# Transformer layer with stick-breaking and differential attention and routed experts

A Trainium2 kernel in Tile, and a series of changes to it. Each change is traced through the code, then its result is given.

For each pair of heads the kernel projects the normalised input to keys, queries and values, splitting operands into a high and a low part so that TensorE sums several products in PSUM. `sb_row_items` or `df_row_items` then fill rows of attention weights in SBUF, `turn_rows` transposes them in 128 by 128 blocks, and `value` sums them against V in one PSUM bank that is evacuated into `ot`. After the output projection and the routing, `Moe.run` walks 64 slices, four for each of 16 experts, and weaves the down products of slice i-2 between the gate and up products of slice i. Further phases handle tokens beyond an expert's capacity and write the gated final output. Tiles of one tag share a fixed number of slots, and tracked dependencies between accesses of a tile order the engines.

## The inputs

The reference program's inputs, by name, type and shape:

~~~text
x: float32 [1, 1024, 1024]
p: float32 [1, 1, 1024, 256]
g_mix: float32 [1, 1024]
w_in: float32 [1, 1024, 3072]
lambda_q1: float32 [1, 64]
lambda_k1: float32 [1, 64]
lambda_q2: float32 [1, 64]
lambda_k2: float32 [1, 64]
g_sb_out: float32 [1, 512]
g_df_out: float32 [1, 128]
w_out: float32 [1, 1024, 1024]
g_ffn: float32 [1, 1024]
w_router_group: float32 [1, 1024, 4]
b_router_group: float32 [1, 4]
w_router_expert: float32 [1, 1024, 16]
b_router_expert: float32 [1, 16]
w_expert_gate: float32 [1, 16, 1024, 512]
w_expert_up: float32 [1, 16, 1024, 512]
w_expert_down: float32 [1, 16, 512, 1024]
g_ple: float32 [1, 1024]
w_ple_gate: float32 [1, 1024, 1024]
w_ple_proj: float32 [1, 256, 1024]
g_final: float32 [1024]
~~~

## The kernel

This version passes the check below. Parts that the changes do not touch are left out, as marked.

~~~python
import math
from contextlib import ExitStack
import concourse.bass as bass
import concourse.tile as tile
from concourse import mybir
FT = mybir.dt.float32
FR = mybir.dt.float32r
BF = mybir.dt.bfloat16
I32 = mybir.dt.int32
AF = mybir.ActivationFunctionType
OP = mybir.AluOpType
AX = mybir.AxisListType.X
PSUM = bass.MemoryType.PSUM
DRAM = bass.MemoryType.DRAM
D = 1024
S = 1024
NB = S // 128
NC = D // 128
EPS = 1e-6
NEG = -1e30
NE = 16
FE = 512
CAP = 192
TURN = (0, 1, 2, 11, 3, 4, 12, 5, 6, 13, 7, 8, 14, 9, 10, 15)
REST = [(64, 64, 64, 48, 48, 32, 32, 32, 32, 16, 16, 0, 0, 0, 0, 0)[x] for x in TURN]
GROUPS = [[TURN.index(x) for x in g] for g in ((0,), (1, 2), (3, 4), (5, 6), (7, 8), (9, 10))]
PLE0, KEPT = 5, 5
def bcast(ap, n):
    return bass.AP(tensor=ap.tensor, offset=ap.offset, ap=[[0, 128], [1, n]])
class Ctx:
    pass
def scatter(k, out, idx, src, before):
    i = k.nc.gpsimd.indirect_dma_start(out=out, out_offset=bass.IndirectOffsetOnAxis(ap=idx, axis=0),
                                       in_=src, in_offset=None)
    for o in before:
        k.tc.declare_no_dep(i.ins, o.ins, reason="other rows")
    before.append(i)
def split(nc, hi, lo, src, eng=None):
    nc.scalar.activation(hi, src, AF.Copy)
    (eng or nc.vector).tensor_tensor(lo, src, hi.bitcast(FT), OP.subtract)
def rstd_steps(nc, pool, ss, n, shape, tag):
    v = pool.tile(shape, FT, name="rs_v", tag=tag + "v")
    i = pool.tile(shape, I32, name="rs_i", tag=tag + "i")
    y = pool.tile(shape, FT, name="rs_y", tag=tag + "y")
    t = pool.tile(shape, FT, name="rs_t", tag=tag + "t")
# ... lines 46 to 53 left out
    def vyy():
        if one:
            nc.vector.scalar_tensor_tensor(t, y, v, y, op0=OP.mult, op1=OP.mult)
        else:
            mul(t, y, y)
            mul(t, t, v)
# ... lines 60 to 76 left out
    else:
# ... lines 78 to 80 left out
        yield
def rstd_of(nc, pool, ss, n, shape, tag):
    steps = rstd_steps(nc, pool, ss, n, shape, tag)
    y = next(steps)
    for _ in steps:
        pass
    return y
def rmsnorm_rows(nc, pool, out, x, g, junk, tag):
    ss = pool.tile([128, 1], FT, name="ss", tag=tag + "ss")
    nc.scalar.activation(junk, x, AF.Square, accum_out=ss)
    r = rstd_of(nc, pool, ss, D, [128, 1], tag)
    nc.vector.scalar_tensor_tensor(out, x, r, g, op0=OP.mult, op1=OP.mult)
    return r
def consts(k, pa):
    nc, pool = k.nc, k.cp
    k.ji = ji = pool.tile([128, 128], I32, name="ji")
    nc.gpsimd.iota(ji, pattern=[[1, 128]], base=0, channel_multiplier=-1)
    k.ident = pool.tile([128, 128], FT, name="ident")
    nc.vector.tensor_scalar(k.ident, ji, 0.0, None, op0=OP.is_equal)
    k.identb = pool.tile([128, 128], BF, name="identb")
    nc.vector.tensor_copy(k.identb, k.ident)
    k.maskb = pool.tile([128, 128], BF, name="maskb")
    nc.vector.tensor_scalar(k.maskb, ji, 0.0, NEG, op0=OP.is_ge, op1=OP.mult)
    k.ones = pool.tile([128, 1], FT, name="ones")
    nc.vector.memset(k.ones, 1.0)
def lambdas(k):
    nc, pool = k.nc, k.cp
    row = k.rows.tile([128, S], FT, name="row")
# ... lines 109 to 117 left out
    lam = pool.tile([1, 1], FT, name="lam1")
    nc.vector.scalar_tensor_tensor(lam, ls[:, 1:2], -k.lam0, ls[:, 0:1], op0=OP.add, op1=OP.subtract)
    k.neglam = pool.tile([128, 1], FT, name="neglam")
    nc.gpsimd.partition_broadcast(k.neglam, lam, channels=128)
def load_x(k, pa, b):
    k.xt[b] = pa.tile([128, D], FT, name="xt", bufs=5)
    k.nc.sync.dma_start(k.xt[b], k.x[0, b * 128:(b + 1) * 128, :])
def square(k, pa, b, ss):
    junk = pa.tile([128, D], FT, name="junk", bufs=1)
    k.nc.scalar.activation(junk, k.xt[b], AF.Square, accum_out=ss)
def gained(k, b, g):
    k.nc.gpsimd.tensor_tensor(k.ht[b], k.xt[b], g, OP.mult)
def normed(k, b, r, g, parts):
    n = D // parts
    for c in range(0, D, n):
        f = slice(c, c + n)
        k.nc.vector.scalar_tensor_tensor(k.ht[b][:, f], k.xt[b][:, f], r, g[:, f], op0=OP.mult, op1=OP.mult)
        yield
def turned(k, pp, b, c):
    ps = pp.tile([128, 4, 128], FT, name="tpa")
    for j in range(4):
        k.nc.tensor.transpose(ps[:, j, :], k.ht[b][:, (c + j) * 128:(c + j + 1) * 128], k.ident)
    return ps
def halves(k, b, c, ps):
    half, q0 = b // 4, (b % 4) * 128
    hi, lo = k.hT[half][c // 4][:, :, q0:q0 + 128], k.hT[half][2][:, c:c + 4, q0:q0 + 128]
    return (lambda: k.nc.scalar.activation(hi, ps, AF.Copy),
            lambda: k.nc.vector.tensor_tensor(lo, ps, hi.bitcast(FT), OP.subtract))
def load_raw(k, col):
    raw = k.wp.tile([128, NC, 128], FT, name="wraw", bufs=2)
    k.nc.sync.dma_start(raw, k.w_in[0, :, col:col + 128].rearrange("(c p) n -> p c n", p=128))
    return raw
def split_hi(k, raw):
    hi = k.wp.tile([128, NC, 128], FR, name="whi", bufs=2)
    k.last_hi = k.nc.scalar.activation(hi, raw, AF.Copy)
    return hi
def split_lo(k, raw, hi, eng=None):
    lo = k.wp.tile([128, NC, 128], BF, name="wlo", bufs=2)
    k.last_lo = (eng or k.nc.vector).tensor_tensor(lo, raw, hi.bitcast(FT), OP.subtract)
    return lo
def load_w(k, col, eng=None):
    raw = load_raw(k, col)
    hi = split_hi(k, raw)
    return hi, split_lo(k, raw, hi, eng)
def group_items(k, W, spans, evac):
    nc = k.nc
    items = []
    for s0, s1 in spans:
# ... lines 166 to 168 left out
        def mm(c0, s0=s0, s1=s1, half=half, o=o, n=n, st=st):
            if c0 == 0:
                st["ps"] = k.pmm.tile([128, 512], FT, name="mm", bufs=2)
            ps = st["ps"][:, :n]
            hi, lo = W()
            hT = k.hT[half][c0 // 4][:, :, o:o + n]
            hv, wv = top(k.hT[half][c0 // 4])[:, :, o:o + n], top(hi)
            for c in range(c0, c0 + 2):
                nc.tensor.matmul(ps, hi[:, c, :], hT[:, c % 4, :], start=(c == 0), stop=False)
                nc.tensor.matmul(ps, wv[:, c, :], k.hT[half][2][:, c, o:o + n], start=False, stop=False)
                nc.tensor.matmul(ps, lo[:, c, :], hv[:, c % 4, :], start=False, stop=(c == NC - 1))
            if c0 == NC - 2:
                with k.tc.high_priority(offset=k.boost):
                    evac(s0, s1, ps)
        items += [(n / 512 * 1.3, lambda c0=c0, mm=mm: mm(c0)) for c0 in range(0, NC, 2)]
    return items
HALVES = ((0, 512), (512, 1024))
QUARTERS = ((0, 256), (256, 512), (512, 768), (768, 1024))
ROWS2 = ((0, 64), (64, 128))
def evac_k(k, P):
    nc = k.nc
    def f(s0, s1, ps):
        s = slice(s0, s1)
        for i, (a, b) in enumerate(ROWS2):
            oa, ob = ROWS2[1 - i]
            nc.scalar.activation(P.K[i][a:b, s], ps[a:b], AF.Copy)
            nc.vector.tensor_tensor(P.K[i][oa:ob, s], ps[a:b], P.K[i][a:b, s].bitcast(FT), OP.subtract)
    return f
# ... lines 197 to 208 left out
def evac_v(k, P):
    nc = k.nc
    def f(s0, s1, ps):
        n = (s1 - s0) // 128
        b0 = s0 // 128
        vt = k.wk.tile([128, 512], FT, name="vt", bufs=1)
        nc.scalar.activation(vt[:, :n * 128], ps, AF.Copy)
        pt = k.pmm.tile([128, 4, 128], FT, name="mm", bufs=2)
# ... lines 217 to 228 left out
def pair(k, p):
    P = Ctx()
# ... lines 231 to 243 left out
PAIR_TILES = [f"{n}{i}" for n in ("K", "Qh", "Ql", "V") for i in range(2)]
def alloc_pair(k, P, pool):
    P.K = [pool.tile([128, S], FR, name=f"K{i}") for i in range(2)]
    P.Qh = [pool.tile([128, S], FR, name=f"Qh{i}") for i in range(2)]
    P.Ql = [pool.tile([128, S], FR, name=f"Ql{i}") for i in range(2)]
    P.V = [pool.tile([128, NB, 128], FR, name=f"V{i}") for i in range(2)]
def weights_item(k, P, i, eng=None):
    def f():
        P.W[i] = load_w(k, P.cols[i], eng)
    return (0.0, f)
def value_projection(k, P):
    g = group_items(k, lambda: P.W[2], HALVES, evac_v(k, P))
    turn = (0.45, lambda: P.turns.pop(0)())
    return g[:4] + [turn], g[4:] + [turn]
def key_query_projection(k, P):
    items = group_items(k, lambda: P.W[0], HALVES, evac_k(k, P))
    items.append(weights_item(k, P, 2))
    return items + group_items(k, lambda: P.W[1], HALVES, evac_q(k, P, P.qscale))
def chunks_of(n):
    if n <= 512:
        return [(0, n)]
    w = (n // 128 + 1) // 2 * 128
    return [(0, n - w), (n - w, n)]
def scores(k, P, c, i, c0, c1, mask):
    nc = k.nc
    z = k.pz.tile([128, 512], FT, name="z", bufs=3)
    w = c1 - c0
    wm = max(w, 256)
    q = slice(i * 128, (i + 1) * 128)
    nc.tensor.matmul(z[:, :wm], P.Qh[c][:, q], P.K[c][:, c0:c0 + wm], start=True, stop=False)
    nc.tensor.matmul(z[:, :wm], P.Ql[c][:, q], P.K[c][:, c0:c0 + wm], start=False, stop=not mask)
    if mask:
        nc.tensor.matmul(z[:, w - 128:w], k.identb, k.maskb, start=False, stop=True)
    return z[:, :w]
def turn_rows(k, pr, rows, g, W):
    nc = k.nc
    ps = k.ptp.tile([128, 2, 2, 128], FT, name="tp", bufs=2)
    hi = k.wt.tile([128, 2, 2, 128], FR, name="wth")
    lo = k.wt.tile([128, 2, 2, 128], FR, name="wtl")
    for jj in range(2):
        j = 2 * g + jj
        for ii in range(2):
            if j <= 2 * pr + ii:
                nc.tensor.transpose(ps[:, jj, ii, :], rows[ii][:, j * 128:(j + 1) * 128], k.ident)
    with k.tc.high_priority(offset=k.boost):
        if g < pr:
            split(k.nc, hi, lo, ps)
        else:
            nc.gpsimd.memset(hi[:, 1, 0, :].bitcast(FT), 0.0)
            nc.gpsimd.memset(lo[:, 1, 0, :].bitcast(FT), 0.0)
            split(nc, hi[:, 0], lo[:, 0], ps[:, 0])
            split(nc, hi[:, 1, 1, :], lo[:, 1, 1, :], ps[:, 1, 1, :])
    W[g] = hi, lo
def sb_row_items(k, P, h, i, out):
    nc = k.nc
    n = (i + 1) * 128
    items = []
    st = {}
    ch = chunks_of(n)
    for c0, c1 in reversed(ch):
        def f(c0=c0, c1=c1):
            if c1 == n:
                st["b"] = k.rows.tile([128, S], FT, name="row")
                st["k"] = k.rows.tile([128, S], FT, name="keep", bufs=2)
            beta, keep = st["b"], st["k"]
            z = scores(k, P, h, i, c0, c1, c1 == n)
            nc.scalar.activation(keep[:, c0:c1], z, AF.Sigmoid, scale=-1.0)
            nc.scalar.activation(beta[:, c0:c1], z, AF.Sigmoid)
            if c0 == 0:
                a = keep[:, :n][:, ::-1]
                nc.vector.tensor_tensor_scan(a, a, k.zeros.to_broadcast([128, n]), 1.0, op0=OP.mult, op1=OP.add)
                nc.vector.tensor_tensor(beta[:, :n - 1], beta[:, :n - 1], keep[:, 1:n], OP.mult)
                out.append(beta)
        items.append(((c1 - c0) / 512 * 0.43, f))
    return items
def df_row_items(k, P, i, out):
# ... lines 320 to 325 left out
    for c in range(2):
        st = {}
        for x, (c0, c1) in enumerate(ch):
            def f(c=c, x=x, c0=c0, c1=c1, st=st):
                if x == 0:
                    st["row"] = (k.rows.tile([128, S], FT, name="keep", bufs=2) if c
                                 else k.rows.tile([128, S], FT, name="row"))
                    st["m"] = k.wk.tile([128, 4], FT, name="dfm", bufs=6)
                row, m = st["row"], st["m"]
                z = scores(k, P, c, i, c0, c1, False)
                nc.vector.tensor_tensor_reduce(row[:, c0:c1], z, k.dist[:, off + c0:off + c1], scale=1.0,
                                               scalar=-3e38, op0=OP.add, op1=OP.max, accum_out=m[:, x:x + 1])
                if x < len(ch) - 1:
# ... lines 339 to 344 left out
                r = k.wk.tile([128, 1], FT, name="dfr", bufs=6)
# ... lines 346 to 358 left out
def attend_items(k, P):
    nc = k.nc
    units = []
    for pr in range(NB // 2):
        for h in range(1 if P.df else 2):
            rows = []
            score = []
            for ii in range(2):
                if P.df:
                    score += df_row_items(k, P, 2 * pr + ii, rows)
                else:
                    score += sb_row_items(k, P, h, 2 * pr + ii, rows)
            units.append((pr, h, rows, score))
    OT = {}
    def value_items(pr, h, rows):
        W = {}
        st = {}
        nj = 2 * pr + 2
        def turn(g):
            turn_rows(k, pr, rows, g, W)
        def value(g):
            if g == 0:
                st["po"] = k.ppv.tile([128, 256], FT, name="pv", bufs=1)
            po = st["po"]
            hi, lo = W.pop(g)
            for jj in range(2):
                j = 2 * g + jj
                wh, wl = (t[:, jj].rearrange("p a b -> p (a b)") for t in (hi, lo))
                v0, v1 = (P.V[0][:, j, :], P.V[1][:, j, :]) if P.df else (P.V[h][:, j, :], None)
                first, last = j == 0, j == nj - 1
                nc.tensor.matmul(po, v0, wh, start=first, stop=False)
                nc.tensor.matmul(po, v0, wl, start=False, stop=last and not P.df)
                if P.df:
                    nc.tensor.matmul(po, v1, wh, start=False, stop=last)
            if g < pr:
                return
            if h == 0:
                OT[pr] = k.wk.tile([128, 256], FT, name="ot", bufs=3)
            ot = OT[pr]
            with k.tc.high_priority(offset=k.boost):
                if P.df:
                    nc.scalar.activation(ot, po, AF.Copy)
                else:
                    (a, b), (oa, ob) = ROWS2[h], ROWS2[1 - h]
                    t = k.wk.tile([128, 256], FT, name="ofold", bufs=2)
                    nc.scalar.activation(t[a:b], po[oa:ob], AF.Copy)
                    nc.vector.tensor_tensor(ot[a:b], po[a:b], t[a:b], OP.add)
        np = 6 if P.df else 4
        T = [(0.43, lambda g=g: turn(g)) for g in range(pr + 1)]
        V = [(np * 0.15, lambda g=g: value(g)) for g in range(pr + 1)]
# ... lines 409 to 444 left out
def finish_o(k, ot, P, pr):
    nc = k.nc
    q = slice(pr * 256, (pr + 1) * 256)
    nc.sync.dma_start(k.oT_d[P.ch][:, q], ot)
    if P.df or P.ch:
        sq = k.wk.tile([128, 256], FT, name="sq", bufs=2)
    else:
        sq = k.sums[:, q]
    nc.scalar.activation(sq, ot, AF.Square)
    if not P.df:
        if P.ch:
            nc.gpsimd.tensor_tensor(k.sums[:, q], k.sums[:, q], sq, OP.add)
# ... lines 457 to 459 left out
    ps = k.pz.tile([128, 512], FT, name="z", bufs=3)
    for i in range(2):
        nc.tensor.matmul(ps[:, i:i + 1], sq[:, i * 128:(i + 1) * 128], k.ones, start=True, stop=True)
    nc.scalar.activation(k.ss[:, 2 * pr:2 * pr + 2, max(P.ch - 3, 0)], ps[:, 0:2], AF.Copy,
                         scale=1.0 if P.df else 0.25)
def distances(k):
    nc = k.nc
    k.dist = k.ac.tile([128, S], FT, name="sums")
    nc.gpsimd.iota(k.dist, pattern=[[1, S]], base=-(S - 128), channel_multiplier=-1,
                   allow_small_or_imprecise_dtypes=True)
    big = k.rows.tile([128, S], FT, name="row")
    nc.vector.tensor_scalar(big, k.dist, 0.0, NEG, op0=OP.is_gt, op1=OP.mult)
    nc.vector.tensor_tensor(k.dist, k.dist, big, OP.add)
def first_pair(k, P, pa, pp):
    nc = k.nc
    k.xt, k.ht = {}, {b: pa.tile([128, D], FT, name="ht", bufs=8) for b in range(NB)}
    row, g = pa.tile([1, D], FT, name="grow", bufs=1), pa.tile([128, D], FT, name="gmix", bufs=1)
# ... lines 477 to 486 left out
    ss = [pa.tile([128, 1], FT, name="ss1", bufs=8) for _ in range(NB)]
# ... lines 488 to 490 left out
    def ahead(b, n=99):
        for _, _ in zip(range(n), steps[b]):
            pass
    def scaled(b):
        if b in by_vector:
            list(normed(k, b, r[b], g, 1))
        else:
            nc.scalar.activation(k.ht[b], k.ht[b], AF.Copy, scale=r[b])
    def gain(b):
        if b not in by_vector:
            gained(k, b, g)
# ... lines 502 to 536 left out
    K, Q = ([f for _, f in group_items(k, lambda i=i: P.W[i], QUARTERS, ev[i])] for i in range(2))
    def block(b):
        ahead(b)
        scaled(b)
    def turn(b):
        for c in (0, 4):
            do[b, c] = halves(k, b, c, turned(k, pp, b, c))
    def split_up(b, c):
        for f in do[b, c]:
            f()
    def begin(b):
        square(k, pa, b, ss[b])
        gain(b)
        if b + 2 < NB:
            load_x(k, pa, b + 2)
# ... lines 552 to 570 left out
def phase_attention(k, moe, pq):
# ... lines 572 to 577 left out
    k.hT = [[hp.tile([128, 4, 512], FR, name=f"hT{h}{x}") for x in range(2)]
            + [hp.tile([128, NC, 512], BF, name=f"hT{h}2")] for h in range(2)]
    out.hp = hp
    k.wp = k.right.enter_context(tc.tile_pool(name="wp", bufs=2, side="right"))
# ... lines 582 to 585 left out
    pa = start.enter_context(tc.tile_pool(name="pa", bufs=2))
    pp = start.enter_context(tc.tile_pool(name="pap", bufs=4, space=PSUM))
    P = Ps[0]
# ... lines 589 to 593 left out
    pool = lambda name, bufs, **kw: st.enter_context(
        tc.tile_pool(name=name, bufs=bufs, reuse_waits="tile", **kw))
    k.ac = c1 = pool("ac", 1)
    k.wk = pool("wk", 2)
    k.rows = pool("rows", 4)
    k.wt = pool("wt", 3)
    qk = [pool("qk1", 1), qk0]
    k.pz = pool("pz", 3, space=PSUM)
    k.ptp = pool("ptp", 2, space=PSUM)
    k.ppv = pool("ppv", 1, space=PSUM)
    k.zeros = c1.tile([128, 1], FT, name="zeros")
    nc.gpsimd.memset(k.zeros, 0.0)
    k.sums = c1.tile([128, S], FT, name="sums")
    k.ss = c1.tile([128, NB, 5], FT, name="ss")
    for p in range(8):
        P = Ps[p]
# ... lines 610 to 613 left out
        if p == 7:
            v0, v1 = value_projection(k, P)
            wo = out_weights(k)
            with tc.issue_after(anchor[0].ins), tc.issue_after(anchor[1].ins):
                out.constants()
            run_items(items[:ends["v"]], v0, wo[:4])
            out.space(0)
            run_items(items[ends["v"]:ends[0]], v1, wo[4:])
            out.space(1)
            mid = ends[0] + 2
# ... lines 624 to 630 left out
        Q = Ps[p + 1]
# ... lines 632 to 641 left out
    k.pq = pq.enter_context(tc.tile_pool(name="pq", bufs=2, space=PSUM, reuse_waits="tile"))
    out.own_banks()
    k.ppp = k.ctx.enter_context(tc.tile_pool(name="ple", bufs=2, reuse_waits="tile"))
# ... lines 645 to 656 left out
def out_weights(k):
    nc = k.nc
    k.woh, k.wol = [], []
    def f(c):
        raw = k.wp.tile([128, D], FT, name="wraw", bufs=2)
        nc.sync.dma_start(raw, k.w_out[0, c * 128:(c + 1) * 128, :])
        k.woh.append(k.base.tile([128, D], FR, name=f"woh{c}", tag=PAIR_TILES[c]))
        k.wol.append(k.base.tile([128, D], BF, name=f"wol{c}", tag=f"wol{c}"))
# ... lines 665 to 667 left out
class OutPhase:
    def __init__(self, k):
        self.k, self.st = k, ExitStack()
        self.wk = self.pool("dwk", 2)
        k.rt = self.pool("rt", 2)
        self.O, self.X1, self.rs, self.lg = {}, {}, {}, {}
    def pool(self, name, bufs, **kw):
        return self.st.enter_context(
            self.k.tc.tile_pool(name=name, bufs=bufs, reuse_waits="tile", side="right", **kw))
    def constants(self):
        k, nc = self.k, self.k.nc
        self.gn = gn = self.wk.tile([128, NC], FT, name="gn", bufs=1)
# ... lines 680 to 686 left out
    def space(self, half):
        k, hp = self.k, self.hp
        tile = lambda t, x, n=2: hp.tile([128, n, D], t, name=f"od{half}{x}", tag=f"hT{half}{x}")
        a, b = tile(FT, 0), tile(FR, 1)
        if half:
            self.xt2 = [a[:, 0], a[:, 1]]
# ... lines 693 to 695 left out
        else:
            self.oraw = [a[:, 0], a[:, 1]]
            self.onh = [b[:, 0], b[:, 1]]
            c = tile(BF, 2, 4)
            self.onl = [c[:, 0], c[:, 1]]
            self.gf = c[:, 2:4].rearrange("p a b -> p (a b)").bitcast(FT)
            k.nc.sync.dma_start(self.gf, bcast(k.g_ffn, D))
    def bank(self, tag):
        k = self.k
        shape = [128, 512]
        if k.shared:
            return (k.pz.tile(shape, FT, name="z", bufs=3) if tag == "sm"
                    else k.ptp.tile(shape, FT, name="tp", bufs=2))
        return self.pb.tile(shape, FT, name="d" + tag, bufs=2)
    def own_banks(self):
        self.pb = self.st.enter_context(self.k.tc.tile_pool(name="db", bufs=2, space=PSUM, reuse_waits="tile"))
    def scales(self, qt):
        k, nc, wk = self.k, self.k.nc, self.wk
        self.rs[qt] = rstd_of(nc, wk, k.ss[:, 2 * qt:2 * qt + 2, :], 128, [128, 2, 5], "o")
    def normed(self, b):
# ... lines 716 to 721 left out
        nc.sync.dma_start(raw, k.oT_d[:, :, b * 128:(b + 1) * 128].rearrange("c p s -> p c s"))
        sc = lambda i: rs[:, b % 2, i:i + 1].to_broadcast([128, 128])
        bc = self.bank("t")
        nc.tensor.transpose(bc[:, 0:128], sc(0), k.ident)
# ... lines 726 to 736 left out
    def proj_items(self, b):
        k, nc = self.k, self.k.nc
        st = {}
        def mm(hf, c0):
            oh, ol = self.O[b]
            ov = top(oh)
            f = slice(hf * 512, (hf + 1) * 512)
            if hf == 0 and c0 == 0:
                self.X1[b] = xt = self.xt2[b % 2]
                nc.sync.dma_start(xt, k.x[0, b * 128:(b + 1) * 128, :])
            if c0 == 0:
                st["ps"] = k.pmm.tile([128, 512], FT, name="mm", bufs=2)
            ps, xt = st["ps"], self.X1[b]
            for c in range(c0, c0 + 2):
                nc.tensor.matmul(ps, oh[:, c, :], k.woh[c][:, f], start=(c == 0), stop=False)
                nc.tensor.matmul(ps, ov[:, c, :], k.wol[c][:, f], start=False, stop=False)
                nc.tensor.matmul(ps, ol[:, c, :], top(k.woh[c])[:, f], start=False, stop=(c == NC - 1))
            if c0 == NC - 2:
                nc.vector.tensor_tensor(xt[:, f], ps, xt[:, f], OP.add)
                if hf:
                    nc.sync.dma_start(k.x1_d[b * 128:(b + 1) * 128, :], xt)
# ... lines 758 to 772 left out
    def turn(self, b, c):
# ... lines 774 to 780 left out
        if b == NB - 1:
            if c == 0:
                self.sq = self.wk.tile([128, 2], FT, name="sq2", bufs=1)
# ... lines 784 to 805 left out
    def routes(self, b):
        route(self.k, b, *self.lg.pop(b))
def route_consts(k):
    nc = k.nc
    p = k.cp
    wr = k.rt.tile([128, NC, 20], FT, name="wrf", bufs=1)
    gc = k.rt.tile([128, NC], FT, name="gc", bufs=1)
# ... lines 813 to 817 left out
    k.wr = k.rt.tile([128, NC, 40], FR, name="wr", bufs=1)
    split(nc, k.wr[:, :, 0:20], k.wr[:, :, 20:40], wr)
    k.br = k.rt.tile([128, 20], FT, name="br", bufs=1)
    nc.sync.dma_start(k.br[:, 0:4], bcast(k.b_router_group, 4))
    nc.sync.dma_start(k.br[:, 4:20], bcast(k.b_router_expert, 16))
    k.ios = p.tile([128, CAP], BF, name="ios")
    nc.gpsimd.iota(k.ios, pattern=[[1, CAP]], base=0, channel_multiplier=0, allow_small_or_imprecise_dtypes=True)
    k.io = p.tile([128, 16], FT, name="io")
    nc.vector.tensor_copy(k.io, k.ios[:, 0:16])
    k.gpc = p.tile([128, NC], FT, name="gpc")
    with nc.allow_non_contiguous_dma(reason="gains by feature"):
        nc.sync.dma_start(k.gpc, k.g_ple[0].rearrange("(c p) -> p c", p=128))
    k.turn, k.caps = (p.tile([128, 16], FT, name=nm) for nm in ("turn", "caps"))
# ... lines 831 to 833 left out
    k.wt16 = k.rt.tile([128, 16], FT, name="wt16", bufs=1)
    nc.vector.tensor_scalar(k.wt16, k.io, -1.0, 16.0, op0=OP.mult, op1=OP.add)
    k.acum = k.rt.tile([128, 16], BF, name="acum", bufs=1)
    nc.vector.memset(k.acum, 0.0)
    k.tri = k.rt.tile([128, 128], BF, name="tri", bufs=1)
    k.onesb = k.rt.tile([128, 128], BF, name="onesb", bufs=1)
    nc.vector.tensor_scalar(k.tri, k.ji, 0.0, None, op0=OP.is_gt)
    nc.vector.memset(k.onesb, 1.0)
    k.tok = p.tile([128, 2, NB, 2], FT, name="tok")
# ... lines 843 to 846 left out
    k.it = p.tile([128, 12], FT, name="it")
    nc.gpsimd.iota(k.it, pattern=[[128, 12]], base=0, channel_multiplier=1, allow_small_or_imprecise_dtypes=True)
    k.rank = p.tile([128, 2, NB], FT, name="rank")
    k.chose = p.tile([128, 2, NB, 16], BF, name="chose")
    k.slots = p.tile([128, 2, 2, 16], FT, name="slots")
    nc.vector.memset(k.slots, 0.0)
def pick(k, sc, m, n, wts):
    nc, rt = k.nc, k.rt
    v = rt.tile([128, n], FT, name="pk_v", bufs=3)
    vm = rt.tile([128, 1], FT, name="pk_m", bufs=6)
    oh = rt.tile([128, n], FT, name="pk_o", bufs=6)
# ... lines 858 to 861 left out
def route(k, b, lg, rstd):
    nc, rt = k.nc, k.rt
    col = lambda nm: rt.tile([128, 1], FT, name=nm, bufs=2)
    L = rt.tile([128, 20], FT, name="L")
# ... lines 866 to 870 left out
    G, E = L[:, 0:4], L[:, 4:20]
# ... lines 872 to 874 left out
    eg = rt.tile([128, 4], FT, name="eg")
# ... lines 876 to 879 left out
    pen = rt.tile([128, 4], FT, name="pen")
    nc.vector.tensor_scalar(pen, og, 1.0, 1e30, op0=OP.subtract, op1=OP.mult)
    Lm = rt.tile([128, 16], FT, name="Lm")
# ... lines 883 to 887 left out
    L2 = rt.tile([128, 16], FT, name="L2")
# ... lines 889 to 898 left out
    A = rt.tile([128, 16], BF, name="A")
# ... lines 900 to 905 left out
    for i, o in enumerate((o1, o2)):
        j16 = rt.tile([128, 16], FT, name="j16")
        r = k.rank[:, i, b:b + 1]
        nc.vector.scalar_tensor_tensor(j16, rk[:, 0:16], 1.0, o, op0=OP.mult, op1=OP.mult, accum_out=r)
        row = rt.tile([128, CAP], BF, name="row", bufs=2)
        nc.vector.tensor_scalar(row, k.ios, r, None, op0=OP.is_equal)
        ids = rt.tile([128, 2, 16], BF, name="ids", bufs=2)
# ... lines 913 to 922 left out
def route_tail(k, rt):
    nc, cp = k.nc, k.cp
    tile = lambda s, nm, t=FT: rt.tile(s, t, name="cn_" + nm, bufs=1)
    over = lambda x: x[:, :, None].to_broadcast([128, 16, 16])
    along = lambda x: x[:, None, :].to_broadcast([128, 16, 16])
    M = [tile([128, 16, 16], f"m{x}") for x in range(2)]
    cnt = k.bank("sm")
    nc.tensor.matmul(cnt[:, 0:16], k.onesb, k.acum, start=True, stop=True)
    k.put = cp.tile([128, 2, NE], I32, name="put")
# ... lines 932 to 940 left out
    k.idx0 = cp.tile([128, 2], I32, name="idx0")
# ... lines 942 to 948 left out
    P = tile([128, 16, 16], "p")
    nc.vector.tensor_tensor(P, along(place), over(k.turn), OP.is_equal)
    w = tile([128, 2, NE], "w")
    for x in range(2):
# ... lines 953 to 955 left out
        if x == 0:
            k.idx = cp.tile([128, NE], I32, name="idx")
            nc.vector.tensor_scalar(k.idx, k.put[:, 0, :], S - 1, None, op0=OP.bitwise_and)
    k.idxo = cp.tile([128, len(GROUPS)], I32, name="idxo")
# ... lines 960 to 967 left out
    k.orderi = cp.tile([1, NE], I32, name="orderi")
# ... lines 969 to 972 left out
def route_rest(k, rt, n, P, M):
    nc, cp = k.nc, k.cp
    tile = lambda s, nm, t=FT: rt.tile(s, t, name="cn_" + nm, bufs=1)
# ... lines 976 to 993 left out
    k.ek = cp.tile([128, 16], FT, name="ek")
# ... lines 995 to 1000 left out
    k.sk = cp.tile([128, 16], FT, name="sk")
# ... lines 1002 to 1004 left out
    k.nk = cp.tile([1, 1], I32, name="nk")
    nc.vector.tensor_copy(k.nk, ce[0:1, 15:16])
def ple_weights(k, raws):
    nc, pl = k.nc, k.ppp
    k.pin = pl.tile([128, NB, 256], FT, name="pin", bufs=1)
    nc.sync.dma_start(k.pin, k.p[0, 0].rearrange("(b p) n -> p b n", p=128))
    k.plh, k.pll = pl.tile([128, 2, D], FR, name="plh", bufs=1), pl.tile([128, 2, D], BF, name="pll", bufs=1)
    for c in range(2):
        raw = raws.tile([128, D], FT, name="mrawd", bufs=3)
        nc.sync.dma_start(raw, k.w_ple_proj[0, c * 128:(c + 1) * 128, :])
        split(nc, k.plh[:, c], k.pll[:, c], raw)
def ple_front(k, b, bank):
# ... lines 1017 to 1021 left out
    ph, pw = (pl.tile([128, 2, 128], t, name=n) for n, t in (("pTh", FR), ("pTl", BF)))
# ... lines 1023 to 1036 left out
def nothing():
    pass
def rest_rows(group):
    step = 64 if REST[group[0]] > 32 else 32
    return [(t, x * step, REST[t]) for x, t in enumerate(group)]
class Moe:
    def __init__(self, k):
        self.k, self.st = k, ExitStack()
        self.XT, self.W, self.Wd, self.E, self.raw, self.rawd = {}, {}, {}, {}, {}, {}
    def pool(self, name, bufs, **kw):
        return self.st.enter_context(self.k.tc.tile_pool(name=name, bufs=bufs, reuse_waits="tile", **kw))
    def banks(self):
        self.pgu = self.pool("mgu", 2, space=PSUM)
        self.py = self.pool("mpy", 1, space=PSUM)
    def fetch(self, idx):
        k, n = self.k, idx.shape[0]
        xr = self.xp.tile([128, D], FT, name="xr", bufs=2)
        k.nc.gpsimd.indirect_dma_start(out=xr[0:n], out_offset=None, in_=k.h2_d,
                                       in_offset=bass.IndirectOffsetOnAxis(ap=idx, axis=0))
        return xr
    def turn(self, xr, rows, places, c):
        k, nc = self.k, self.k.nc
        tp = self.pt.tile([128, 4, 128], FT, name="mt")
# ... lines 1060 to 1070 left out
    def new_x(self, t):
        if t not in self.XT:
            self.XT[t] = (self.xp.tile([128, NC, CAP], FR, name="xh", bufs=3),
                          self.xp.tile([128, NC, CAP], BF, name="xbl", bufs=3))
    def prepare(self, t):
        k = self.k
        todo = []
        main = self.fetch(k.idx[:, t:t + 1] if t else k.idx0[:, 0:1])
        self.new_x(t)
        for x, g in enumerate(GROUPS):
            if t == g[0]:
                parts = rest_rows(g)
                rows = sum(parts[-1][1:])
                rest = self.fetch(k.idxo[0:rows, x:x + 1] if t else k.idx0[0:rows, 1:2])
                for u in g:
                    self.new_x(u)
                places = [(u, 128, n, at) for u, at, n in parts]
                todo += [lambda c=c: self.turn(rest, rows, places, c) for c in (0, 4)]
        todo += [lambda c=c: self.turn(main, 128, [(t, 0, 128, 0)], c) for c in (0, 4)]
        return todo
    def bank(self):
        return self.pt.tile([128, 4, 128], FT, name="mt").rearrange("p a b -> p (a b)")
# ... lines 1093 to 1100 left out
    def load(self, i):
# ... lines 1102 to 1105 left out
        for w, nm in ((k.w_expert_gate, "g"), (k.w_expert_up, "u")):
            raw = wp.tile([128, NC, 128], FT, name="mraw" + nm, bufs=3)
            nc.sync.dma_start(raw, w[0, e, :, f * 128:(f + 1) * 128].rearrange("e (c p) n -> p (e c) n", p=128))
            self.raw[i].append(raw)
    def weights(self, i, eng=None):
# ... lines 1111 to 1113 left out
        W = []
        for raw, nm in zip(self.raw.pop(i), "gu"):
            hi = wp.tile([128, NC, 128], FR, name="mhi" + nm)
            bl = wp.tile([128, NC, 128], BF, name="mbl" + nm)
# ... lines 1118 to 1120 left out
    def load_down(self, i):
        k, nc, wp = self.k, self.k.nc, self.wp
        t, f = divmod(i, 4)
        e = self.expert(t)
        self.rawd[i] = raw = wp.tile([128, D], FT, name="mrawd", bufs=3)
        nc.sync.dma_start(raw, k.w_expert_down[0, e, f * 128:(f + 1) * 128, :].rearrange("e p n -> (e p) n"))
    def weights_down(self, i, eng=None):
        nc, wp = self.k.nc, self.wp
        if i not in self.rawd:
            self.load_down(i)
        wh, wl = wp.tile([128, D], FR, name="mdh"), wp.tile([128, D], BF, name="mdl")
        split(nc, wh, wl, self.rawd.pop(i), eng)
        self.Wd[i] = wh, wl
    def gate_up(self, i, between):
        nc, xp = self.k.nc, self.xp
        n = 128 + REST[i // 4]
        xh, xl = (x[:, :, 0:n] for x in self.XT[i // 4])
        xv = top(self.XT[i // 4][0])[:, :, 0:n]
        ps = self.pgu.tile([128, 2, CAP], FT, name="gu")[:, :, 0:n]
        for x, (hi, bl) in enumerate(self.W.pop(i)):
            hv = top(hi)
            for c in range(NC):
                between.pop((x * NC + c, 0), nothing)()
                nc.tensor.matmul(ps[:, x], hi[:, c], xh[:, c], start=(c == 0), stop=False)
                between.pop((x * NC + c, 1), nothing)()
                nc.tensor.matmul(ps[:, x], hv[:, c], xl[:, c], start=False, stop=False)
                nc.tensor.matmul(ps[:, x], bl[:, c], xv[:, c], start=False, stop=(c == NC - 1))
        h = self.hid[i % 3]
        hl = xp.tile([128, 128], BF, name="hidl", bufs=3)
        with self.k.tc.high_priority(offset=150):
            sg = xp.tile([128, CAP], FT, name="sg")[:, 0:n]
            nc.scalar.activation(sg, ps[:, 0], AF.Silu)
            nc.vector.tensor_tensor(sg, sg, ps[:, 1], OP.mult)
            nc.scalar.activation(h[:, 0:n], sg, AF.Copy)
            nc.vector.tensor_tensor(hl, sg[:, 0:128], h[:, 0:128].bitcast(FT), OP.subtract)
            if n > 128:
                nc.vector.tensor_tensor(h[:, CAP:CAP + n - 128], sg[:, 128:n], h[:, 128:n].bitcast(FT), OP.subtract)
        return h, hl
    def down(self, i, hid, ya, yb):
        mm = self.k.nc.tensor.matmul
        t, f = divmod(i, 4)
        wh, wl = self.Wd.pop(i)
        hh, hl = hid
        hv, wv = top(hh), top(wh)
        first, last = f == 0, f == 3
        S2 = [slice(hf * 512, (hf + 1) * 512) for hf in range(2)]
        out, rest = [], []
        for a, b, s in zip(ya, yb, S2):
            out.append(lambda s=s, a=a: mm(a, hh[:, 0:128], wh[:, s], start=first, stop=False))
            for x in (0, 256):
                u, v = slice(x, x + 256), slice(s.start + x, s.start + x + 256)
                out.append(lambda a=a, u=u, v=v: mm(a[:, u], hv[:, 0:128], wl[:, v], start=False, stop=False))
                out.append(lambda a=a, u=u, v=v: mm(a[:, u], hl, wv[:, v], start=False, stop=last and u.start > 0))
            rest.append(lambda s=s, b=b: mm(b, hh[:, 128:256], wh[:, s], start=first, stop=False))
            rest.append(lambda s=s, b=b: mm(b, hv[:, 128:256], wl[:, s], start=False, stop=last))
        return out, (rest if REST[t] else [])
    def finish(self, t, ya, yb):
        k, nc, xp = self.k, self.k.nc, self.xp
        r = REST[t]
        oa = xp.tile([128, D], FT, name="yo", bufs=2)
        ob = xp.tile([128, D], FT, name="yo", bufs=2) if r else None
        with k.tc.high_priority(offset=150):
            for hf in range(2):
                s = slice(hf * 512, (hf + 1) * 512)
                if hf:
                    nc.vector.tensor_copy(oa[:, s], ya[hf])
                else:
                    nc.scalar.activation(oa[:, s], ya[hf], AF.Copy)
                if r:
                    nc.scalar.activation(ob[0:r, s], yb[hf][64:64 + r], AF.Copy)
                    nc.vector.tensor_tensor(ob[0:r, s], ob[0:r, s], yb[hf][0:r], OP.add)
        scatter(k, k.y_d, k.put[:, 0, t:t + 1], oa, k.y_writes)
        if r:
            scatter(k, k.y_d, k.put[0:r, 1, t:t + 1], ob[0:r], k.y_writes)
    def start(self):
        self.wp = self.pool("mw", 2)
        self.weights(0, self.k.nc.gpsimd)
        self.weights_down(0, self.k.nc.gpsimd)
    def tokens(self):
        self.xp = self.pool("mx", 2, side="right")
        self.pt = self.pool("mtp", 2, space=PSUM, side="right")
        self.hid = [self.xp.tile([128, 256], FR, name=f"hid{x}", bufs=1) for x in range(3)]
        for h in self.hid:
            self.k.nc.gpsimd.memset(h[:, 128:256].bitcast(FT), 0.0)
        return self.prepare(0)
    def run(self):
        n = 4 * NE
        todo = []
        hid = {0: self.gate_up(0, {})}
        y = {}
        for i in range(1, n + 2):
            if i + 1 < n:
                self.weights(i + 1)
            if i < n:
                self.weights_down(i)
            if i % 4 == 1 and i // 4 + 1 < NE:
                todo = self.prepare(i // 4 + 1)
            f, at = 0, {}
            if i >= 2:
                j = i - 2
                e, f = divmod(j, 4)
                c = e - 4
                if 0 <= c < NC and f == 2:
                    final_split(self.k, c)
                if f == 0:
                    y[e] = [[self.py.tile([128, 512], FT, name=f"y{nm}{h}") for h in range(2)] for nm in "ab"]
                do, pairs = self.down(j, hid.pop(j), *y[e])
                w = (6, 4, 4, 0)[f]
                at = {(w + x, 0): g for x, g in enumerate(do)}
                at.update(zip([(x, 0) for x in ((0, 2, 3, 5), (0, 2, 3, 14), (0, 1, 2, 3), (10, 11, 12, 13))[f]], pairs))
            for x in {2: (1, 4), 3: (1, 15)}.get(i % 4, ()):
                if todo:
                    assert (x, 0) not in at
                    at[x, 0] = todo.pop(0)
            if i == n + 1:
                for b in range(KEPT, NB - 1):
                    self.k.parts[b] = ple_front(self.k, b, self.bank)
            if i < n:
                hid[i] = self.gate_up(i, at)
            for x in sorted(at):
                at[x]()
            if i >= 2 and f == 3:
                self.finish(e, *y.pop(e))
def top(t):
    v = t.bitcast(BF)
    if len(t.shape) == 2:
        return v.rearrange("p (n two) -> p n two", two=2)[:, :, 1]
    return v.rearrange("p c (n two) -> p c n two", two=2)[:, :, :, 1]
def phase_rest(k):
    nc, tc = k.nc, k.tc
    with tc.tile_pool(name="rs", bufs=1) as sp, tc.tile_pool(name="rp", bufs=1, space=PSUM) as pp:
# ... lines 1252 to 1256 left out
        with tc.For_i(0, n, 1) as i:
            ek = sp.tile([128, 1], FT, name="r_e")
            nc.vector.tensor_copy(ek, k.ek[:, bass.ds(i, 1)])
            base = sp.tile([128, 1], FT, name="r_s")
            nc.vector.tensor_scalar(base, k.sk[:, bass.ds(i, 1)], -1.0, -1.0, op0=OP.mult, op1=OP.add)
            b1 = sp.tile([128, 2], FT, name="r_b")
            nc.vector.tensor_scalar(b1[:, 0:1], ek, float(D), None, op0=OP.mult)
            nc.vector.tensor_scalar(b1[:, 1:2], ek, float(FE), None, op0=OP.mult)
            wi = sp.tile([128, 12], I32, name="r_w")
            nc.vector.tensor_scalar(wi[:, 0:8], it[:, 0:8], b1[:, 0:1], None, op0=OP.add)
            nc.vector.tensor_scalar(wi[:, 8:12], it[:, 0:4], b1[:, 1:2], None, op0=OP.add)
            mine = sp.tile([128, 16], FT, name="r_m")
            nc.vector.tensor_scalar(mine, k.io, ek, None, op0=OP.is_equal)
            sel = sp.tile([128, 2 * NB, 16], FT, name="r_c")
            nc.vector.tensor_tensor(sel, k.chose.rearrange("p i b e -> p (i b) e"),
                                    mine[:, None, :].to_broadcast([128, 2 * NB, 16]), OP.mult)
            key = sp.tile([128, 2 * NB], FT, name="r_k")
# ... lines 1274 to 1277 left out
            ids = pp.tile([128, 4, 128], FT, name="r_tp")[:, 0, 0:2]
            for x in range(2 * NB):
                row = sp.tile([128, 128], FT, name="r_row", bufs=2)
                nc.vector.tensor_scalar(row, k.ios[:, 0:128], key[:, x:x + 1], None, op0=OP.is_equal)
                nc.tensor.matmul(ids, row, k.tok[:, x // NB, x % NB, :], start=(x == 0), stop=(x == 2 * NB - 1))
            tv = sp.tile([128, 2], FT, name="r_v")
            nc.vector.tensor_copy(tv, ids)
            ti = sp.tile([128, 1], I32, name="r_t")
            none = sp.tile([128, 1], FT, name="r_n")
# ... lines 1287 to 1291 left out
            tg = sp.tile([128, 1], I32, name="r_g")
            nc.vector.tensor_scalar(tg, ti, S - 1, None, op0=OP.bitwise_and)
            xr = sp.tile([128, D], FT, name="r_x")
            nc.gpsimd.indirect_dma_start(out=xr, out_offset=None, in_=k.h2_d, in_offset=off(tg[:, 0:1]))
            xT = sp.tile([128, NC, 128], FT, name="r_xT")
            for c in range(0, NC, 4):
                tp = pp.tile([128, 4, 128], FT, name="r_tp")
# ... lines 1299 to 1301 left out
            ps = [pp.tile([128, FE], FT, name=f"r_p{x}") for x in range(2)]
            for c in range(NC):
                for x, w in enumerate((wg, wu)):
                    t = sp.tile([128, D], FT, name="r_wt", bufs=2)[:, 0:FE]
                    nc.gpsimd.indirect_dma_start(out=t, out_offset=None, in_=w, in_offset=off(wi[:, c:c + 1]))
                    nc.tensor.matmul(ps[x], xT[:, c], t, start=(c == 0), stop=(c == NC - 1))
            hid = sp.tile([128, FE], FT, name="r_h")
            nc.scalar.activation(hid, ps[0], AF.Silu)
            nc.vector.tensor_tensor(hid, hid, ps[1], OP.mult)
            hT = sp.tile([128, 4, 128], FT, name="r_hT")
            tp = pp.tile([128, 4, 128], FT, name="r_tp")
# ... lines 1313 to 1315 left out
            y = [pp.tile([128, 512], FT, name=f"r_p{h}") for h in range(2)]
            for f in range(4):
                t = sp.tile([128, D], FT, name="r_wt", bufs=2)
# ... lines 1319 to 1321 left out
            yo = sp.tile([128, D], FT, name="r_x")
# ... lines 1323 to 1325 left out
def final_load(k):
    k.fraw = []
    for c in range(NC):
        k.fraw.append(k.base.tile([128, D], FT, name=f"fraw{c}", tag=PAIR_TILES[c]))
        k.nc.sync.dma_start(k.fraw[c], k.w_ple_gate[0, c * 128:(c + 1) * 128, :])
    k.fwh, k.fwl = [], []
def final_split(k, c):
    nc = k.nc
    raw = k.fraw[c]
    hi = k.base.tile([128, D], FR, name=f"fwh{c}", tag=PAIR_TILES[c - 1]) if c else k.keep.tile([128, D], FR, name="fwh0")
    k.fwh.append(hi)
    k.fwl.append(k.base.tile([128, D], BF, name=f"fwl{c}", tag=f"wol{c}"))
# ... lines 1338 to 1340 left out
def phase_final(k):
    nc, tc = k.nc, k.tc
    with tc.tile_pool(name="fk", bufs=2, reuse_waits="tile") as wk, \
            tc.tile_pool(name="fq", bufs=2, space=PSUM, reuse_waits="tile") as pq, \
            tc.tile_pool(name="fp", bufs=3, space=PSUM, reuse_waits="tile") as pp:
        PP = {KEPT: k.kept}
        parts = k.parts
        bank = lambda: pq.tile([128, 512], FT, name="pq")
        gl = wk.tile([128, D], FT, name="gfin", bufs=1)
        X2, H, R, Y, G = {}, {}, {}, {}, {}
        def load(b):
            rows = slice(b * 128, (b + 1) * 128)
            X2[b] = wk.tile([128, D], FT, name="x2", bufs=4)
            nc.sync.dma_start(X2[b], k.x1_d[rows, :])
            Y[b] = [wk.tile([128, D], FT, name="yg", bufs=4) for i in range(2)]
            for i in range(2):
                nc.sync.dma_start(Y[b][i], k.y_d[i * S + b * 128:i * S + (b + 1) * 128, :])
        def front(b):
# ... lines 1359 to 1361 left out
            hh, hl = (wk.tile([128, NC, 128], t, name=n, bufs=3) for n, t in (("h3h", FR), ("h3l", BF)))
            for c in range(0, NC, 4):
                tp = pp.tile([128, 4, 128], FT, name="ft")
# ... lines 1365 to 1368 left out
            ss = wk.tile([128, 1], FT, name="fss")
            nc.scalar.activation(wk.tile([128, D], FT, name="fo"), x2, AF.Square, accum_out=ss)
            R[b] = rstd_of(nc, wk, ss, D, [128, 1], "f")
        def gate(b):
# ... lines 1373 to 1375 left out
            if pt is None:
                pt = wk.tile([128, D], FT, name="ppi")
                nc.sync.dma_start(pt, k.pp_d[b * 128:(b + 1) * 128, :])
            gt = wk.tile([128, D], FT, name="gt")
            o = wk.tile([128, D], FT, name="fo")
            cuts = [(0, 512), (512, 512)] if b < NB - 1 else [(0, 512), (512, 256), (768, 256)]
            ss = wk.tile([128, 3], FT, name="ess")
            for x, (at, n) in enumerate(cuts):
                f = slice(at, at + n)
                ps = pp.tile([128, 512], FT, name="fy")[:, 0:n]
# ... lines 1386 to 1399 left out
        def finish(b):
            gt, o, ss = G.pop(b)
            r = rstd_of(nc, wk, ss[:, 0:1], D, [128, 1], "e")
            for q, (at, n) in enumerate([(0, D)] if b < NB - 1 else [(0, 512), (512, 512)]):
                f = slice(at, at + n)
                nc.vector.scalar_tensor_tensor(o[:, f], gt[:, f], r, gl[:, f], op0=OP.mult, op1=OP.mult)
                (nc.scalar if q else nc.sync).dma_start(k.out[0, b * 128:(b + 1) * 128, f], o[:, f])
# ... lines 1407 to 1410 left out
        for b in range(KEPT + 1, NB):
            if b + 1 < NB:
                parts[b + 1] = ple_front(k, b + 1, bank)
            PP[b] = wk.tile([128, D], FT, name=f"pp{b}", bufs=1)
# ... lines 1415 to 1423 left out
def hybrid_kernel(tc, ins, out, dbg={}):
# ... lines 1425 to 1431 left out
    with ExitStack() as ctx:
        k.dp = ctx.enter_context(tc.tile_pool(name="dram", bufs=1, space=DRAM))
        dram = lambda n, s, t=FT: dbg[n] if n in dbg else k.dp.tile(s, t, name=n + "_d")
        k.cp = ctx.enter_context(tc.tile_pool(name="consts", bufs=1))
# ... lines 1436 to 1441 left out
        k.wts = k.cp.tile([128, 2, NB], FT, name="wts")
        k.ctx = ctx
        k.base = ctx.enter_context(tc.tile_pool(name="base", bufs=1, reuse_waits="tile"))
# ... lines 1445 to 1447 left out
        bank = lambda: k.pq.tile([128, 512], FT, name="pq")
        spare = out.hp.tile([128, 2, D], FT, name="spare", tag="hT11")
# ... lines 1450 to 1459 left out
        k.keep = keep = ctx.enter_context(tc.tile_pool(name="keep", bufs=1, side="right", reuse_waits="tile"))
# ... lines 1461 to 1470 left out
        k.kept = keep.tile([128, D], FT, name="kept")
# ... lines 1472 to 1475 left out
_INS = ['x', 'p', 'g_mix', 'w_in', 'lambda_q1', 'lambda_k1', 'lambda_q2', 'lambda_k2', 'g_sb_out', 'g_df_out',
        'w_out', 'g_ffn', 'w_router_group', 'b_router_group', 'w_router_expert', 'b_router_expert',
        'w_expert_gate', 'w_expert_up', 'w_expert_down', 'g_ple', 'w_ple_gate', 'w_ple_proj', 'g_final']
_OUTS = [((1, 1024, 1024), 'float32')]
def kernel(**inputs):
# ... lines 1481 to 1487 left out
    for name in _INS:
        a = _np.ascontiguousarray(inputs[name])
        arrays[f"in_{name}_dram"] = a
        args[name] = nc.dram_tensor(f"in_{name}_dram", a.shape, _mybir.dt.from_np(a.dtype),
                                    kind="ExternalInput").ap()
    outs = []
    for i, (shape, dtype) in enumerate(_OUTS):
        dt = _mybir.dt.from_np(_np.dtype(dtype))
        outs.append(nc.dram_tensor(f"out_{i}_dram", shape, dt, kind="ExternalOutput").ap())
# ... lines 1497 to 1501 left out
~~~

## The check

Each version is built for the chip and then run in the instruction-level simulator with its race detector on. The run must end, and the outputs must be finite and agree with the reference within bounds. A version can fail by a data race (a PSUM bank conflict among them), a semaphore race, a deadlock, NaN or inf, wrong values, a read of memory that it has not written, or a refusal by the build. The simulator fills memory that was never written with NaN and refuses most reads of bytes that still belong to an earlier tile. Tile gives a tile its slot at its first write; tiles of one tag take their slots in the order in which the code first writes them, while other ready work may be reordered; a deadlock over slots is found when the kernel is built.

## Change 1, to the kernel above

~~~diff
--- before.py
+++ after.py
@@ -1145,35 +1145,49 @@
                 between.pop((x * NC + c, 1), nothing)()
                 nc.tensor.matmul(ps[:, x], hv[:, c], xl[:, c], start=False, stop=False)
                 nc.tensor.matmul(ps[:, x], bl[:, c], xv[:, c], start=False, stop=(c == NC - 1))
-        h = self.hid[i % 3]
-        hl = xp.tile([128, 128], BF, name="hidl", bufs=3)
         with self.k.tc.high_priority(offset=150):
             sg = xp.tile([128, CAP], FT, name="sg")[:, 0:n]
             nc.scalar.activation(sg, ps[:, 0], AF.Silu)
             nc.vector.tensor_tensor(sg, sg, ps[:, 1], OP.mult)
-            nc.scalar.activation(h[:, 0:n], sg, AF.Copy)
-            nc.vector.tensor_tensor(hl, sg[:, 0:128], h[:, 0:128].bitcast(FT), OP.subtract)
-            if n > 128:
-                nc.vector.tensor_tensor(h[:, CAP:CAP + n - 128], sg[:, 128:n], h[:, 128:n].bitcast(FT), OP.subtract)
-        return h, hl
+            hh, hl = xp.tile([128, CAP], FR, name="hidh", bufs=3), xp.tile([128, CAP], BF, name="hidl", bufs=3)
+            nc.scalar.activation(hh[:, 0:n], sg, AF.Copy)
+            nc.vector.tensor_tensor(hl[:, 0:n], sg, hh[:, 0:n].bitcast(FT), OP.subtract)
+        return hh, hl
     def down(self, i, hid, ya, yb):
         mm = self.k.nc.tensor.matmul
         t, f = divmod(i, 4)
+        r = REST[t]
+        m = slice(128, 128 + r)
         wh, wl = self.Wd.pop(i)
         hh, hl = hid
         hv, wv = top(hh), top(wh)
         first, last = f == 0, f == 3
         S2 = [slice(hf * 512, (hf + 1) * 512) for hf in range(2)]
-        out, rest = [], []
+        out, pairs = [], []
         for a, b, s in zip(ya, yb, S2):
             out.append(lambda s=s, a=a: mm(a, hh[:, 0:128], wh[:, s], start=first, stop=False))
             for x in (0, 256):
                 u, v = slice(x, x + 256), slice(s.start + x, s.start + x + 256)
                 out.append(lambda a=a, u=u, v=v: mm(a[:, u], hv[:, 0:128], wl[:, v], start=False, stop=False))
-                out.append(lambda a=a, u=u, v=v: mm(a[:, u], hl, wv[:, v], start=False, stop=last and u.start > 0))
-            rest.append(lambda s=s, b=b: mm(b, hh[:, 128:256], wh[:, s], start=first, stop=False))
-            rest.append(lambda s=s, b=b: mm(b, hv[:, 128:256], wl[:, s], start=False, stop=last))
-        return out, (rest if REST[t] else [])
+                out.append(lambda a=a, u=u, v=v: mm(a[:, u], hl[:, 0:128], wv[:, v], start=False, stop=last and u.start > 0))
+            def both(s=s, b=b, stop=last and b is yb[0]):
+                mm(b[0:r], hh[:, m], wh[:, s], start=first, stop=last and b is yb[1])
+                mm(b[64:64 + r], hv[:, m], wl[:, s], start=first, stop=stop)
+            pairs.append(both)
+        def rest():
+            mm(yb[0][0:r], hl[:, m], wv[:, S2[0]], start=False, stop=last)
+            mm(yb[1][64:64 + r], hl[:, m], wv[:, S2[1]], start=False, stop=last)
+        def three(x):
+            mm(yb[x][0:r], hh[:, m], wh[:, S2[x]], start=first, stop=last)
+            for i in range(2):
+                p, y = 32 + 32 * i, yb[i]
+                if x == 0:
+                    mm(y[p:p + r], hv[:, m], wl[:, S2[i]], start=first, stop=False)
+                else:
+                    mm(y[p:p + r], hl[:, m], wv[:, S2[i]], start=False, stop=last)
+        if 0 < r <= 32:
+            return out, [lambda: three(0), lambda: three(1)]
+        return out, (pairs + [rest] if r else [])
     def finish(self, t, ya, yb):
         k, nc, xp = self.k, self.k.nc, self.xp
         r = REST[t]
@@ -1187,7 +1201,8 @@
                 else:
                     nc.scalar.activation(oa[:, s], ya[hf], AF.Copy)
                 if r:
-                    nc.scalar.activation(ob[0:r, s], yb[hf][64:64 + r], AF.Copy)
+                    p1 = 64 if r > 32 else 32 + 32 * hf
+                    nc.scalar.activation(ob[0:r, s], yb[hf][p1:p1 + r], AF.Copy)
                     nc.vector.tensor_tensor(ob[0:r, s], ob[0:r, s], yb[hf][0:r], OP.add)
         scatter(k, k.y_d, k.put[:, 0, t:t + 1], oa, k.y_writes)
         if r:
@@ -1199,9 +1214,6 @@
     def tokens(self):
         self.xp = self.pool("mx", 2, side="right")
         self.pt = self.pool("mtp", 2, space=PSUM, side="right")
-        self.hid = [self.xp.tile([128, 256], FR, name=f"hid{x}", bufs=1) for x in range(3)]
-        for h in self.hid:
-            self.k.nc.gpsimd.memset(h[:, 128:256].bitcast(FT), 0.0)
         return self.prepare(0)
     def run(self):
         n = 4 * NE
@@ -1227,7 +1239,7 @@
                 do, pairs = self.down(j, hid.pop(j), *y[e])
                 w = (6, 4, 4, 0)[f]
                 at = {(w + x, 0): g for x, g in enumerate(do)}
-                at.update(zip([(x, 0) for x in ((0, 2, 3, 5), (0, 2, 3, 14), (0, 1, 2, 3), (10, 11, 12, 13))[f]], pairs))
+                at.update({(w + (0, 5, 9)[x], 1): g for x, g in enumerate(pairs)})
             for x in {2: (1, 4), 3: (1, 15)}.get(i % 4, ()):
                 if todo:
                     assert (x, 0) not in at
~~~

The change replaces the three fixed `hid` tiles with rotating `hidh` tiles, widens the `hidl` tiles and regroups the down projection's extra-row matmuls by partition range. Two things are to be checked: whether every partition range of `yb` that `finish` reads holds its full set of products under the `start` flags of `both`, `rest` and `three`, and whether the new keys in `at` keep all pieces in a valid order.

For `r` of 64 or 48, `both` opens `b[0:r]` and `b[64:64 + r]` with `start=first`, true only at f = 0. These are quadrants 0-1 and 2-3. The Trainium skill's page "PSUM — Partial Sum Buffer" says such a start clears written bits only in the quadrants it writes, so neither disturbs the other. `rest` adds `hl` products to `yb[0][0:r]` and `yb[1][64:64 + r]`. For 32 or 16, `three(0)` opens `yb[0][0:r]`, `yb[0][32:32 + r]` and `yb[1][64:64 + r]`; `three(1)` opens `yb[1][0:r]` and adds `hl`. `p1` is 64, or 32 and 64, to match. Each bank's two ranges sum to all three products.

The ten pieces of `out` take (w, 0) to (w+9, 0), with w+9 at most 15. The extra pieces take (w, 1), (w+5, 1) and (w+9, 1), so no key repeats and the opening pieces come first. `gate_up` pops both kinds for 0 to 15, and `sorted(at)` runs what is left. `hidh` of slice i is read two trips later, within three slots; columns 128 to 128+r are written because n is 128+r.

Verdict: it passes the check.

Result: the version passed the check.

## Change 2, on top of change 1

~~~diff
--- before.py
+++ after.py
@@ -294,6 +294,9 @@
             split(nc, hi[:, 0], lo[:, 0], ps[:, 0])
             split(nc, hi[:, 1, 1, :], lo[:, 1, 1, :], ps[:, 1, 1, :])
     W[g] = hi, lo
+def apart(k, i, mine, other):
+    k.tc.add_to_no_dep_group(mine, i.ins)
+    k.tc.declare_no_dep(i.ins, group=other, reason="other columns")
 def sb_row_items(k, P, h, i, out):
     nc = k.nc
     n = (i + 1) * 128
@@ -311,8 +314,9 @@
             nc.scalar.activation(beta[:, c0:c1], z, AF.Sigmoid)
             if c0 == 0:
                 a = keep[:, :n][:, ::-1]
-                nc.vector.tensor_tensor_scan(a, a, k.zeros.to_broadcast([128, n]), 1.0, op0=OP.mult, op1=OP.add)
-                nc.vector.tensor_tensor(beta[:, :n - 1], beta[:, :n - 1], keep[:, 1:n], OP.mult)
+                scan = nc.vector.tensor_tensor_scan(a, a, k.zeros.to_broadcast([128, n]), 1.0, op0=OP.mult, op1=OP.add)
+                apart(k, scan, "scan", "pv")
+                nc.gpsimd.tensor_tensor(beta[:, :n - 1], beta[:, :n - 1], keep[:, 1:n], OP.mult)
                 out.append(beta)
         items.append(((c1 - c0) / 512 * 0.43, f))
     return items
@@ -378,7 +382,7 @@
             turn_rows(k, pr, rows, g, W)
         def value(g):
             if g == 0:
-                st["po"] = k.ppv.tile([128, 256], FT, name="pv", bufs=1)
+                st["po"] = k.pv[:, 0:256]
             po = st["po"]
             hi, lo = W.pop(g)
             for jj in range(2):
@@ -601,8 +605,9 @@
     k.pz = pool("pz", 3, space=PSUM)
     k.ptp = pool("ptp", 2, space=PSUM)
     k.ppv = pool("ppv", 1, space=PSUM)
-    k.zeros = c1.tile([128, 1], FT, name="zeros")
-    nc.gpsimd.memset(k.zeros, 0.0)
+    k.pv = k.ppv.tile([128, 512], FT, name="pv", bufs=1)
+    k.zeros = k.pv[:, 511:512]
+    k.tc.add_to_no_dep_group("scan", nc.vector.memset(k.zeros, 0.0).ins)
     k.sums = c1.tile([128, S], FT, name="sums")
     k.ss = c1.tile([128, NB, 5], FT, name="ss")
     for p in range(8):
~~~

The change keeps one `k.pv` bank for the `po` sums and `k.zeros`, adds no-dependency groups around the scan, and moves the `beta` product to GpSimd. Two things are to be checked: whether the groups as populated leave every needed order between accesses to `k.pv` in place, and whether column 511 stays zero while `start=True` matmuls write columns 0 to 255.

`apart` adds its instruction to group `mine` and drops its edges to the members of group `other`. Its one caller is the scan, with "scan" and "pv". The memset also joins "scan". No instruction joins "pv", and none declares itself independent of "scan". The declaration therefore has no partner: memset before scan, scan against value matmul, and evacuating read against the next unit's first matmul all keep their edges. Accesses of two engines to one PSUM bank of one tile are serialized even where their columns differ, so DVE and PE do not meet in it. These edges run from earlier to later code, and tag `pv` is requested once, so no wait for its slot turns them into a circle.

`k.pv` holds 512 float32 per partition, one 2 KiB bank. `po` is `k.pv[:, 0:256]`, and `wh` and `wl` are 256 columns wide. A start clears written bits over the bank, not data, and VectorE reads data whatever the bits say. Column 511 keeps the memset's zero. The `beta` product touches SBUF alone, so GpSimd may do it.

Verdict: it passes the check.

Result: the version passed the check.

## Change 3, on top of change 2

~~~diff
--- before.py
+++ after.py
@@ -390,10 +390,10 @@
                 wh, wl = (t[:, jj].rearrange("p a b -> p (a b)") for t in (hi, lo))
                 v0, v1 = (P.V[0][:, j, :], P.V[1][:, j, :]) if P.df else (P.V[h][:, j, :], None)
                 first, last = j == 0, j == nj - 1
-                nc.tensor.matmul(po, v0, wh, start=first, stop=False)
-                nc.tensor.matmul(po, v0, wl, start=False, stop=last and not P.df)
+                apart(k, nc.tensor.matmul(po, v0, wh, start=first, stop=False), "pv", "scan")
+                apart(k, nc.tensor.matmul(po, v0, wl, start=False, stop=last and not P.df), "pv", "scan")
                 if P.df:
-                    nc.tensor.matmul(po, v1, wh, start=False, stop=last)
+                    apart(k, nc.tensor.matmul(po, v1, wh, start=False, stop=last), "pv", "scan")
             if g < pr:
                 return
             if h == 0:
~~~

The change puts the value matmuls into group `pv` and declares them independent of group `scan`. Two things are to be checked: whether those matmuls and the scans' reads of `k.zeros` may touch the one `k.pv` bank with no order between them, and whether the matmuls still wait for the reads that evacuate the previous `po`.

The scan is in group "scan" and independent of "pv"; now every value matmul is in "pv" and independent of "scan". All edges between the two kinds are gone. A scan is a VectorE read of `k.zeros`, column 511 of `k.pv`, on partitions 0 to 127. A value matmul is a TensorE write of columns 0 to 255 of the same 2 KiB bank on the same partitions.

Nothing else orders some pairs of them. The matmuls of unit (pr = 0, h = 1) wait for their own `wh`, `wl` and V. The scan of row i = 3 in unit (1, 0) waits for its own `keep`, and its result feeds a later turn. VectorE can therefore be reading the bank for 512 elements when TensorE starts. The Trainium skill's page "PSUM — Partial Sum Buffer" counts two engines in one bank and quadrant as a collision even at disjoint columns; the hardware does not arbitrate. This pair is a data race.

The evacuations of `po` belong to neither group, so the next unit's matmuls still wait for them. That edge does nothing for the scans that VectorE runs after the evacuation.

Verdict: it fails with a data race.

Result: the version failed with a data race.

~~~text
PsumBankConflict: PSUM bank conflict (core 0): PE WRITE(pv_698) and the earlier DVE READ(pv_698) both use PSUM bank 5, partitions 0-31, and nothing orders them: the earlier instruction is DVE instruction #146 and engine PE is only synchronized with DVE instructions through #145. Two engines may not access one 2048-byte PSUM bank within the same 32-partition quadrant at the same time, reads included and whether or not their bytes overlap (here partitions 0-127 on DVE and 0-127 on PE): the bank is one single-ported RAM per partition and the hardware does not arbitrate. On trn2 the NEFF runs to completion and NRT reports TRAINIUM_NC_ERROR_TYPE_PSUM_COLLISION (NRT_EXEC_COMPLETED_WITH_ERR, code 1004), a colliding read can return corrupted data and a colliding Activation or DVE write is mostly dropped; measured for every pairing of a PE write, an Activation read or write and a DVE read or write in one block, clean across quadrants and across banks. Order the two with a semaphore wait, or put them on different banks. (neuron-cc's scheduler fences such pairs, in a pass concourse does not run; Tile serializes the accesses to each PSUM bank.)
[cut]
~~~
